# A change to a kernel

A Trainium2 kernel in Tile. Each change is traced through the code before it is run; then its result is given, and at the end why.

## The inputs

From the reference program:

~~~python
D_MODEL = 1024
BATCH = 1
SEQ = 512
DEPTH = 2
HEAD_DIM = 64
ROPE_THETA = 10000.0
EPS = 1e-6
NEG = -1e30
D_FF = 4 * D_MODEL
N_MEM = 256
MEM_HEADS = 4
NSA_HEADS = 12
NSA_KV_HEADS = 3
NSA_GQA = NSA_HEADS // NSA_KV_HEADS
CMP_BLOCK = 32
CMP_STRIDE = 16
CMP_HIDDEN = 256
SEL_BLOCK = 64
SEL_TOPK = 16
WINDOW = 512
NSA_Q_BLOCK = 32
SEL_FORCE = 1e9
DIL_PATTERNS = ((128, 1), (512, 4), (2048, 16))
N_DIL_GROUPS = 3
DIL_SLOTS = 8
DIL_Q_BLOCK = 64
N_A_LAYERS = DEPTH // 2
N_B_LAYERS = DEPTH - N_A_LAYERS
MEM_W = MEM_HEADS * HEAD_DIM
A_Q = NSA_HEADS * HEAD_DIM
A_KV = NSA_KV_HEADS * HEAD_DIM
A_GATES = 3 * NSA_HEADS
A_IN = A_Q + 6 * A_KV + MEM_W + A_GATES
A_OUT = A_Q + MEM_W
A_SPLITS = (A_Q, A_Q + A_KV, A_Q + 2 * A_KV, A_Q + 3 * A_KV, A_Q + 4 * A_KV, A_Q + 5 * A_KV, A_Q + 6 * A_KV, A_Q + 6 * A_KV + MEM_W)
B_Q = N_DIL_GROUPS * DIL_SLOTS * HEAD_DIM
B_IN = B_Q + MEM_W
B_OUT = DIL_SLOTS * HEAD_DIM + MEM_W
SHARED_KV = 2 * DIL_SLOTS * HEAD_DIM
~~~

The reference program's inputs, by name, type and shape:

~~~text
x: float32 [1, 512, 1024]
mem: float32 [1, 256, 1024]
attn_norm: float32 [2, 1024]
mlp_norm: float32 [2, 1024]
w_up: float32 [2, 1024, 4096]
w_down: float32 [2, 4096, 1024]
mem_norm: float32 [2, 1024]
w_mem_kv: float32 [2, 1024, 512]
mem_q_norm: float32 [2, 64]
mem_k_norm: float32 [2, 64]
a_w_in: float32 [1, 1024, 2212]
a_w_out: float32 [1, 1024, 1024]
a_q_norm: float32 [1, 64]
a_k_norm: float32 [1, 3, 64]
a_cmp_pos: float32 [1, 2, 32, 64]
a_cmp_w1: float32 [1, 2, 2048, 256]
a_cmp_b1: float32 [1, 2, 256]
a_cmp_w2: float32 [1, 2, 256, 64]
a_cmp_b2: float32 [1, 2, 64]
kv_norm: float32 [1024]
w_kv_shared: float32 [1024, 1024]
kv_k_norm: float32 [64]
b_w_in: float32 [1, 1024, 1792]
b_w_out: float32 [1, 768, 1024]
b_q_norm: float32 [1, 3, 64]
~~~

## The kernel

This version passes the check below. Parts that the changes do not touch are left out, as marked.

~~~python
from contextlib import ExitStack
import numpy as np
import concourse.bass as bass
import concourse.tile as tile
from concourse import mybir
F32 = mybir.dt.float32
F32R = mybir.dt.float32r
AF = mybir.ActivationFunctionType
ALU = mybir.AluOpType
AX = mybir.AxisListType
P = 128
D = 1024
S = 512
NB = 4
KT = 8
HD = 64
EPS = 1e-6
NMEM = 256
NEGM = -1e30
GV = ["attn0", "mlp0", "kv", "attn1", "mlp1", "mem0", "mem1"]
GR = ["aq", "ak1", "ak2", "ak0", "mq0", "mk0", "mq1", "mk1", "kk", "bq0", "bq1", "bq2", "b2k", "b2v"]
def bcast(ap, dim, n):
    a = [list(x) for x in ap.ap]
    a.insert(dim, [0, n])
    return bass.AP(tensor=ap.tensor, offset=ap.offset, ap=a)
def kpair(ki, hl):
    return ki[:, hl : hl + 2, :].rearrange("p t d -> p (t d)")
class K:
    def __init__(self, ctx, tc, ins, out):
# ... lines 30 to 50 stand in the diff
        nc = self.nc
        p = t.shape[0]
        shp = list(t.shape)
        ln = self.t("sm", shp)
        y0 = self.t("sm", shp)
        a = self.t("sm", shp)
        nc.scalar.activation(ln, t, AF.Ln)
        nc.scalar.activation(y0, ln, AF.Exp, scale=-0.5)
        nc.vector.tensor_tensor(out=a, in0=y0, in1=y0, op=ALU.mult)
        nc.vector.scalar_tensor_tensor(out=a, in0=a, scalar=-0.5, in1=t, op0=ALU.mult, op1=ALU.mult)
        nc.vector.scalar_tensor_tensor(out=out, in0=a, scalar=1.5, in1=y0, op0=ALU.add, op1=ALU.mult)
    def wload(self, src, lo="v"):
        nc = self.nc
        n = src.shape[-1]
        st = self.t("st", [P, n])
        nc.sync.dma_start(st, src)
        w = self.t("w", [P, 2, n], F32R)
        nc.scalar.activation(w[:, 0, :], st, AF.Copy)
        e = nc.vector if lo == "v" else nc.gpsimd
        e.tensor_tensor(out=w[:, 1, :], in0=st, in1=w[:, 0, :], op=ALU.subtract)
        return w
    def mm3(self, ps, lh, rh, start, stop):
        mm = self.nc.tensor.matmul
        mm(ps, lh[0], rh[0], start=start, stop=False)
        mm(ps, lh[0], rh[1], start=False, stop=False)
        mm(ps, lh[1], rh[0], start=False, stop=stop)
    def gcol(self, gname):
        g = self.t("gcur", [P, HD])
        self.nc.gpsimd.dma_start(g[:, 0:KT], self.ins["gv"][GV.index(gname)])
        return g
# ... lines 81 to 83 left out
        self.nc.gpsimd.dma_start(g, bass.AP(tensor=src.tensor, offset=src.offset, ap=[[0, P], [1, n * HD]]))
        return g
    def part(self, dst, src, g):
        nc = self.nc
        nc.scalar.activation(dst[:, 0], src, AF.Copy, scale=g)
        nc.vector.scalar_tensor_tensor(
            out=dst[:, 1], in0=src, scalar=g, in1=dst[:, 0], op0=ALU.mult, op1=ALU.subtract
        )
    def xg(self, x, gname):
        g = self.gcol(gname)
        out = []
        for k in range(KT):
            a = self.t("act", [P, 2, S], F32R)
            self.part(a, x[k], g[:, k : k + 1])
            out.append(a)
        return out
    def split(self, dst, src, hi="a"):
        nc = self.nc
        if hi == "a":
            nc.scalar.activation(dst[:, 0], src, AF.Copy)
# ... lines 104 to 129 stand in the diff
        nc.gpsimd.dma_start(self.cs, ins["cs"])
        self.ccm = self.c("ccm", [P, NB, 32])
        nc.gpsimd.dma_start(self.ccm, ins["ccm"])
        self.zc = self.c("zc", [P, 1])
        nc.gpsimd.dma_start(self.zc, ins["zc"])
        self.idr = self.c("idr", [P, P], F32R)
        nc.vector.tensor_copy(self.idr, self.idf)
        self.onr = self.c("onr", [P, P], F32R)
        o = self.t("tmp", [P, P])
        nc.vector.memset(o, 1.0)
        nc.vector.tensor_copy(self.onr, o)
        self.bm0 = self.c("bm0", [P, 256], F32R)
        self.bm12 = self.c("bm12", [P, 2, P], F32R)
# ... lines 143 to 148 left out
    def stats_bcast(self, want):
        nc = self.nc
        ps = self.ps(self.pO, [P, S])
        for k in range(KT):
            q = self.t("raw", [P, S])
            nc.scalar.activation(q, self.x[k], AF.Square)
            s = self.t("act", [P, 2, S], F32R)
            nc.vector.tensor_copy(s[:, 0, :], q)
            nc.gpsimd.tensor_tensor(out=s[:, 1, :], in0=q, in1=s[:, 0, :], op=ALU.subtract)
            nc.tensor.matmul(ps, self.onr, s[:, 0, :], start=k == 0, stop=False)
            nc.tensor.matmul(ps, self.onr, s[:, 1, :], start=False, stop=k == KT - 1)
        t = self.t("raw", [P, S])
        nc.vector.tensor_scalar(out=t, in0=ps, scalar1=1.0 / D, scalar2=EPS, op0=ALU.mult, op1=ALU.add)
        if want == "R2":
            r2 = self.t("raw", [P, S])
            nc.vector.reciprocal(out=r2, in_=t)
            return r2
        pt = self.ps(self.pT, [P, NB, 32])
        for b in range(NB):
            nc.tensor.transpose(pt[:, b, :], t[0:32, b * P : (b + 1) * P], self.idf[0:32, 0:32])
        return self.rcols(pt[:, :, 0])
# ... lines 170 to 179 left out
    def stats_rows(self, src, n):
# ... lines 181 to 183 left out
        for b in range(n):
            st = self.t("st", [P, D])
# ... lines 186 to 189 left out
    def normf(self, raw, nh, e, post=None):
# ... lines 191 to 201 left out
    def rope(self, G, cs):
        e = self.nc.gpsimd
        p, nh, _ = G.shape
        B = self.t("tmp", [p, nh, HD])
        h4 = lambda a: a.rearrange("p h (t d) -> p h t d", t=2)
        cb = lambda j: bcast(bcast(cs[:, j, :], 1, 2), 1, nh)
# ... lines 208 to 211 left out
    def mem_kv(self, l):
        nc, ins = self.nc, self.ins
        r, e = self.stats_rows(ins["mem"], 2)
        g = self.gcol(f"mem{l}")
        tiles = []
        for j in range(2):
            st = self.t("st", [P, 4, NMEM])
            nc.sync.dma_start(st, ins["memT"][j])
            for jj in range(2):
                a = self.t("act", [P, 2, 2, NMEM], F32R)
                for q in range(2):
                    k = j * 4 + jj * 2 + q
                    self.part(a[:, :, q, :], st[:, jj * 2 + q, :], g[:, k : k + 1])
                tiles.append(a)
        kf = self.t("memf", [P, 2, 2, 256])
        def evac(b, ps):
            nc.scalar.activation(kf[:, b, 1, :], ps[:, 256:512], AF.Copy, scale=r[:, b : b + 1])
            f = self.normf(ps[:, 0:256], 4, e[:, b : b + 1])
            nc.vector.tensor_tensor(
                out=kf[:, b, 0, :].rearrange("p (h d) -> p h d", d=HD),
                in0=ps[:, 0:256].rearrange("p (h d) -> p h d", d=HD), in1=bcast(f, 2, HD), op=ALU.mult,
            )
        stat = lambda k, b: [tiles[k // 2][:, h, k % 2, b * P : (b + 1) * P] for h in (0, 1)]
        self.proj(None, ins["w_mem"][l], 512, evac, blocks=2, stat=stat)
        return kf
    def mem_attn(self, l, kf, xg, wsrc, e):
        nc = self.nc
        q4 = [self.t("q4", [P, 2, S], F32R) for _ in range(2)]
        gq = self.grow(f"mq{l}")
        nc.vector.tensor_scalar(out=gq, in0=gq, scalar1=HD**-0.5, scalar2=None, op0=ALU.mult)
        def evac(b, ps):
            f = self.normf(ps, 4, e[:, b : b + 1])
            G = self.t("tmp", [P, 4, HD])
            nc.vector.tensor_tensor(
                out=G, in0=ps.rearrange("p (h d) -> p h d", d=HD), in1=bcast(gq[:, 0], 1, 4), op=ALU.mult
            )
            blk = slice(b * P, (b + 1) * P)
            self.q_out(G, f, [q4[0][:, :, blk], q4[1][:, :, blk]])
        self.proj(xg, wsrc, 256, evac, per=4)
        gk = self.grow(f"mk{l}", tag="gcur")
        kk = [self.t("k4", [P, 4, NMEM], F32R) for _ in range(2)]
        for b in range(2):
# ... lines 254 to 257 left out
            ki = self.t("qki", [P, 4, 3, HD], F32R)
# ... lines 259 to 265 left out
        for pr in range(2):
            O = self.ps(self.pO, [P, S])
            pTs = []
            for hp in range(2):
                h = pr * 2 + hp
                pT = self.t("pt4", [P, 2, S])
                for ih in range(2):
                    Sp = self.ps(self.pS, [P, 2, NMEM])
# ... lines 274 to 280 left out
                    p, sm = self.soft(Sp, 2, NMEM)
# ... lines 282 to 298 left out
            oT = self.t("act", [P, 2, S], F32R)
            self.split(oT, O)
            outs.append(oT)
        return outs
    def ksplit(self, ki, src):
        nc = self.nc
        nc.vector.tensor_copy(ki[:, :, 0, :], src)
        nc.vector.tensor_copy(ki[:, :, 2, :], src)
        nc.vector.tensor_tensor(out=ki[:, :, 1, :], in0=src, in1=ki[:, :, 0, :], op=ALU.subtract)
    def soft(self, Sp, nb, n):
        nc = self.nc
# ... lines 310 to 316 stand in the diff
    def pscale(self, p, c):
        self.nc.gpsimd.tensor_scalar(out=p, in0=p, scalar1=c, scalar2=1.0, op0=ALU.mult, op1=ALU.mult)
    def evT(self, dst, src):
        self.n += 1
        if self.n % 2:
            self.nc.vector.tensor_copy(dst, src)
        else:
            self.nc.scalar.activation(dst, src, AF.Copy)
    def q_out(self, t, f, dsts):
# ... lines 326 to 332 left out
        for j in range(0, nq, 4):
            n = min(4, nq - j)
            pt = self.ps(self.pT, [P, n, P])
            for h in range(n):
                nc.tensor.transpose(pt[:, h, :].bitcast(F32R), qi[:, j + h].rearrange("p t d -> p (t d)"), self.idr)
            for h in range(0, n, 2):
                d = dsts[(j + h) // 2]
                if callable(d):
                    d(pt[:, h : h + 2, :])
                else:
# ... lines 343 to 356 stand in the diff
        for b in range(NB):
            t = raw0[b]
            nc.vector.tensor_scalar(
                out=gt[:, b, :], in0=t[:, 384:420], scalar1=nr[:, b : b + 1], scalar2=80.0, op0=ALU.mult, op1=ALU.min
            )
            nc.scalar.activation(gt[:, b, :], gt[:, b, :], AF.Exp)
# ... lines 363 to 381 stand in the diff
        nc.gpsimd.dma_start(csc, ins["csc"])
        kc2s = [self.t("w", [P, 3 * S + 16]) for _ in range(2)]
        for kc2 in kc2s:
            nc.vector.memset(kc2[:, 3 * S - 1 :], 0.0)
        for j in range(3):
            pt = self.ps(self.pT, [P, S])
            for b in range(NB):
                nc.tensor.transpose(pt[:, b * P : (b + 1) * P], raw0[b][:, j * P : (j + 1) * P], self.idf)
# ... lines 390 to 395 left out
        for which in range(2):
            kc2 = kc2s[which]
            ps = self.ps(self.pacc, [96, 256])
            ws = [self.wload(ins["w_c1"][which, j]) for j in range(4)]
            for j in range(4):
                tbf = self.t("tmp", [P, 4, 96])
                src = bass.AP(
                    tensor=kc2.tensor, offset=kc2[:, 8 * j :].offset,
                    ap=[list(kc2.ap[0]), [2, 4], [S, 3], [16, 32]],
                )
                pj = pos[:, which, 4 * j : 4 * j + 4]
                nc.vector.tensor_tensor(
# ... lines 408 to 414 stand in the diff
                        ps, [tb[:, h, i, :] for h in (0, 1)],
                        [ws[j][:, h, i * 256 : (i + 1) * 256] for h in (0, 1)],
                        j == 0 and i == 0, j == 3 and i == 3,
                    )
            b1 = self.t("tmp", [96, 256])
            src = ins["b_c1"]
            nc.gpsimd.dma_start(b1, bass.AP(tensor=src.tensor, offset=src.offset + 256 * which, ap=[[0, 96], [1, 256]]))
            u = self.t("raw", [96, 256])
            nc.vector.tensor_tensor(out=u, in0=ps, in1=b1, op=ALU.add)
# ... lines 424 to 442 left out
            if which == 0:
# ... lines 444 to 449 left out
                G = self.t("tmp", [96, 1, HD])
# ... lines 451 to 454 left out
                ki = self.t("ki", [96, 1, 3, HD], F32R)
                self.ksplit(ki, G)
                pt = self.ps(self.pT, [P, 2, 96])
                for hl in (0, 1):
                    nc.tensor.transpose(pt[:, hl, :].bitcast(F32R), kpair(ki[:, 0], hl), self.idr[0:96, 0:96])
                nc.vector.tensor_copy(KC, pt)
            else:
# ... lines 462 to 477 stand in the diff
        v = self.t("x", [P, NB, 2, HD])
        gn = self.grow("aq", 3)
        nc.vector.tensor_scalar(out=gn[:, 0], in0=gn[:, 0], scalar1=HD**-0.5, scalar2=None, op0=ALU.mult)
        def evac(b, ps):
            nc.scalar.activation(v[:, b].rearrange("p a d -> p (a d)"), ps[:, 384:512], AF.Copy, scale=r[:, b : b + 1])
            f = self.normf(ps[:, 0:384], 6, e[:, b : b + 1])
            h6 = ps[:, 0:384].rearrange("p (h d) -> p h d", d=HD)
            t = self.t("tmp", [P, 6, HD])
            nc.vector.tensor_tensor(out=t[:, 0:4], in0=h6[:, 0:4], in1=bcast(gn[:, 0], 1, 4), op=ALU.mult)
            nc.vector.tensor_tensor(out=t[:, 4:6], in0=h6[:, 4:6], in1=gn[:, 1:3], op=ALU.mult)
            self.rope(t, self.cs[:, b])
            blk = slice(b * P, (b + 1) * P)
            self.q_out(t, f, [q4[0][:, :, blk], q4[1][:, :, blk]])
            ki = self.t("ki", [P, 2, 3, HD], F32R)
            self.ksplit(ki, t[:, 4:6])
            pt = self.ps(self.pT, [P, 2, 2, P])
            for hl in (0, 1):
                for br in (0, 1):
# ... lines 496 to 502 stand in the diff
            Sc = self.ps(self.pS, [P, 4, 32])
            for h in range(4):
                for hl in (0, 1):
                    nc.tensor.matmul(
                        Sc[:, h, :], q4[h // 2][:, h % 2, i * P : (i + 1) * P], KC[:, hl, g * 32 : (g + 1) * 32],
                        start=hl == 0, stop=hl == 1,
                    )
            s = self.t("tmp", [P, 4, 32])
            nc.vector.tensor_tensor(out=s, in0=Sc, in1=bcast(self.ccm[:, i, :], 1, 4), op=ALU.add)
# ... lines 512 to 518 left out
            gc = gt[:, i, :].rearrange("p (h b) -> p h b", b=3)[:, 4 * g : 4 * g + 4, 0]
            if i == 0:
                nc.vector.scalar_tensor_tensor(out=z, in0=z, scalar=self.zc, in1=gc, op0=ALU.mult, op1=ALU.mult)
            else:
                nc.vector.tensor_tensor(out=z, in0=z, in1=gc, op=ALU.mult)
            nc.gpsimd.tensor_tensor(out=s, in0=s, in1=bcast(z, 2, 32), op=ALU.mult)
            nc.tensor.transpose(pc[:, i * P : (i + 1) * P], s.rearrange("p h c -> p (h c)"), self.idf)
        nc.vector.tensor_copy(pcT, pc)
# ... lines 527 to 533 stand in the diff
                nj = 2 * half + 2
                for br in range(2):
                    for j in range(nj):
                        o = P if j == nj - 1 else 0
# ... lines 538 to 546 stand in the diff
        return outs
    def half_a(self, g, h, q, kk, half, gt):
        nc = self.nc
        if half == 0:
            t = self.t("pt4", [P, 2, 2, 256])
            out = [t[:, 0], t[:, 1]]
        else:
            out = [self.t("pt4", [P, 4, 256]) for _ in range(2)]
        for ii in range(2):
            i = half * 2 + ii
            n = (i + 1) * P
            blk = slice(i * P, (i + 1) * P)
            sm = self.t("sm2", [P, 2])
            if i <= 1:
                Sp = self.ps(self.pS, [P, 2, n])
# ... lines 562 to 564 left out
                Sb = [Sp[:, 0, :], Sp[:, 1, :]]
                nm = self.t("sm", [P, 2])
                nc.vector.tensor_reduce(out=nm, in_=Sp, axis=AX.X, op=ALU.max, negate=True)
                nms = [nm[:, 0:1], nm[:, 1:2]]
            else:
                Sb, nms = [], []
                for br in range(2):
                    Sp = self.ps(self.pS, [P, n])
                    for hl in (0, 1):
                        nc.tensor.matmul(Sp, q[:, blk], kk[hl][:, br, 0:n], start=hl == 0, stop=False)
                    nc.tensor.matmul(Sp[:, blk], self.idr, self.cm, start=False, stop=True)
                    nm = self.t("sm", [P, 1])
# ... lines 577 to 667 stand in the diff
                rw = ps[:, hf * 256 : (hf + 1) * 256]
                f = self.normf(rw, 4, e[:, b : b + 1])
                kh = kt[:, hf * 4 : hf * 4 + 4]
                nc.vector.tensor_tensor(
                    out=kh, in0=rw.rearrange("p (h d) -> p h d", d=HD), in1=bcast(gk[:, 0], 1, 4), op=ALU.mult
# ... lines 673 to 687 stand in the diff
        nc.vector.tensor_scalar(out=gq, in0=gq, scalar1=HD**-0.5, scalar2=None, op0=ALU.mult)
        def evac(b, ps):
            f = self.normf(ps, 6, e[:, b : b + 1])
            t = self.t("tmp", [P, 6, HD])
            nc.vector.tensor_tensor(
                out=t.rearrange("p (g s) d -> p g s d", s=2), in0=ps.rearrange("p (g s d) -> p g s d", s=2, d=HD),
                in1=bcast(gq, 2, 2), op=ALU.mult,
# ... lines 695 to 707 stand in the diff
            ki = self.t("ki", [P, 2, 3, HD], F32R)
            self.ksplit(ki, kn[b][:, 2 * sp : 2 * sp + 2, :])
            pt = self.ps(self.pT, [P, 2, 2, P])
            for s in range(2):
                for hl in (0, 1):
# ... lines 713 to 728 stand in the diff
        O1 = self.ps(self.pO, [P, S])
# ... lines 730 to 787 stand in the diff
            for s in range(2):
                nc.tensor.matmul(
                    O0[s * 64 : s * 64 + 64, j * P : j * P + n], vn[:, j, s * HD : (s + 1) * HD], pT0[s][:, j, 0:n],
                    start=j == 0, stop=j == NB - 1,
                )
        for r in range(4):
            for s in range(2):
                nc.tensor.matmul(
                    O1[s * 64 : s * 64 + 64, r * P : (r + 1) * P], vp[:, r, s * HD : (s + 1) * HD], pT1[s][:, r, :],
                    start=True, stop=True,
                )
        pt = self.ps(self.pT, [4, S])
# ... lines 800 to 806 stand in the diff
        s0 = self.t("stt", [P, NB, 4])
        nc.vector.tensor_copy(s0, pt)
        m = self.t("sm", [P, NB, 2])
        nc.vector.tensor_tensor(out=m, in0=s0[:, :, 0:2], in1=st1[:, :, 0:2], op=ALU.min)
        ee = self.t("sm", [P, 2, NB, 2])
        nc.vector.tensor_tensor(out=ee[:, 0], in0=m, in1=s0[:, :, 0:2], op=ALU.subtract)
        nc.vector.tensor_tensor(out=ee[:, 1], in0=m, in1=st1[:, :, 0:2], op=ALU.subtract)
        nc.scalar.activation(ee, ee, AF.Exp)
# ... lines 815 to 824 left out
        pt = self.ps(self.pT, [8, S])
# ... lines 826 to 829 left out
        rows = self.t("raw", [8, S], F32R)
        nc.vector.tensor_copy(rows, pt)
        acc = self.t("raw", [P, S])
        for w_, O in enumerate((O0, O1)):
            pc = self.ps(self.pT, [P, S])
            nc.tensor.matmul(pc, self.sel[:, w_, :], rows, start=True, stop=True)
            cb = self.t("raw", [P, S])
# ... lines 837 to 855 stand in the diff
        k = K(ctx, tc, ins, out)
        nc = tc.nc
        xd = k.dram.tile([KT, P, S], F32, name="xd")
        k.setup()
        k.layer_a()
        if stop != "a":
            k.mlp(0, xd)
# ... lines 863 to 869 left out
def constants():
    c = {}
    c["ident"] = np.eye(P, dtype=np.float32)
    q, kk = np.arange(P)[:, None], np.arange(P)[None, :]
    neg = lambda ok: np.where(ok, 0.0, NEGM).astype(np.float32)
    caus = neg(kk <= q)
    t = np.arange(S).reshape(NB, P).T[:, :, None]
    blk = np.arange(32)[None, None, :]
# ... lines 878 to 888 stand in the diff
            for s in range(2):
                sel[part * 4 + w * 2 + s, w, s * 64 : s * 64 + 64] = 1.0
    c["sel"] = sel
    inv = (10000.0 ** (-np.arange(32) / 32.0)).astype(np.float32)
    def cs(pos):
        ang = (pos.astype(np.float32)[:, None] * inv[None, :]).astype(np.float32).astype(np.float64)
        return np.stack([np.cos(ang), np.sin(ang)], axis=1).astype(np.float32)
    c["cs"] = np.ascontiguousarray(cs(np.arange(S)).reshape(NB, P, 2, 32).transpose(1, 0, 2, 3))
    c["csc"] = np.tile(cs(np.arange(32) * 16 + 31), (3, 1, 1))
    return c
def layout(inp):
# ... lines 900 to 908 left out
    gv = [a["attn_norm"][0], a["mlp_norm"][0], a["kv_norm"], a["attn_norm"][1], a["mlp_norm"][1],
# ... lines 910 to 922 left out
    q, kc, vc, ks, vs, kw, vw, qm, gl = np.split(wa, np.cumsum([768, 192, 192, 192, 192, 192, 192, 256])[:], axis=1)
    o["w_a0"] = ktiles(np.concatenate([kc, vc, gl], axis=1), 2)
# ... lines 925 to 929 left out
    o["w_am"] = ktiles(qm, 4)
    o["w_ao"] = mtiles(a["a_w_out"][0])
# ... lines 932 to 937 left out
    o["w_kv"] = np.stack([ktiles(wk[:, :512], 2), ktiles(wk[:, 512:], 2)])
    wb = a["b_w_in"][0]
    wq = wb[:, :1536].reshape(D, 3, 4, 2, HD)
    o["w_bq"] = np.stack([ktiles(ca(wq[:, :, s]).reshape(D, 384), 2) for s in range(4)])
    o["w_bm"] = ktiles(ca(wb[:, 1536:]), 4)
    o["w_bo"] = mtiles(a["b_w_out"][0])
# ... lines 944 to 953 left out
    ins = {
        k: nc.dram_tensor(f"in_{k}_dram", v.shape, mybir.dt.from_np(v.dtype), kind="ExternalInput").ap()
        for k, v in arrays.items()
    }
# ... lines 958 to 963 left out
~~~

## The check

Each version is built for the chip and then run in the instruction-level simulator with its race detector on. The run must end, and the outputs must be finite and agree with the reference within bounds. A version can fail by a data race, a semaphore race, a deadlock, NaN or inf, wrong values, a read of memory that it has not written, or a refusal by the build. The simulator fills memory that was never written with NaN and refuses most reads of bytes that still belong to an earlier tile. Tile gives a tile its slot at its first write; tiles of one tag take their slots in the order in which the code first writes them, while other ready work may be reordered; a deadlock over slots is found when the kernel is built.

## Change 1, to the kernel above

~~~diff
--- before.py
+++ after.py
@@ -30,21 +30,22 @@
         self.tc, self.nc, self.ins, self.out = tc, tc.nc, ins, out
         ps = lambda n, b: ctx.enter_context(tc.tile_pool(name=n, bufs=b, space=bass.MemoryType.PSUM))
         sb = lambda n, b: ctx.enter_context(tc.tile_pool(name=n, bufs=b))
-        self.pacc, self.pS, self.pT, self.pO = ps("acc", 2), ps("ps", 2), ps("pt", 2), ps("po", 2)
+        self.pacc, self.pS, self.pT, self.pO = ps("acc", 1), ps("ps", 3), ps("pt", 2), ps("po", 2)
         self.one = sb("one", 1)
         self.sb = sb("sb", 1)
         self.dram = ctx.enter_context(tc.tile_pool(name="dram", bufs=1, space=bass.MemoryType.DRAM))
         self.n = 0
+        self.lab = "s"
     BUFS = dict(
-        act=12, st=2, w=5, k4=4, q4=3, pt4=3, p4=2, raw=3, tmp=4, qki=2, ki=2, x=8, sm=10, sm2=6, memf=1,
-        gcur=1, gain=2, stt=4,
+        act=12, st=3, w=5, k4=4, q4=3, pt4=3, p2=6, raw=3, tmp=4, qki=2, ki=2, x=8, sm=10, sm2=6, memf=1,
+        gcur=1, gain=2, stt=4, vcb=1,
     )
     def t(self, tag, shape, dt=F32):
         self.n += 1
-        return self.sb.tile(shape, dt, name=f"{tag}_{self.n}", tag=tag, bufs=self.BUFS[tag])
+        return self.sb.tile(shape, dt, name=f"{self.lab}_{tag}_{self.n}", tag=tag, bufs=self.BUFS[tag])
     def ps(self, pool, shape, dt=F32):
         self.n += 1
-        return pool.tile(shape, dt, name=f"ps{self.n}", tag=pool.name)
+        return pool.tile(shape, dt, name=f"{self.lab}_{pool.name}_{self.n}", tag=pool.name)
     def c(self, name, shape, dt=F32):
         return self.one.tile(shape, dt, name=name)
     def rsqrt(self, t, out, n):
@@ -104,26 +105,44 @@
         else:
             nc.vector.tensor_copy(dst[:, 0], src)
         nc.vector.tensor_tensor(out=dst[:, 1], in0=src, in1=dst[:, 0], op=ALU.subtract)
-    def proj(self, xg, wsrc, n, evac, blocks=NB, per=2, stat=None):
-        ws = [self.wload(wsrc[j]) for j in range(KT // per)]
+    def proj(self, xg, wsrc, n, evac, blocks=NB, per=2, stat=None, wide=False, pool=None, lo="v"):
+        ws = []
+        if not stat:
+            stat = lambda k, b: [xg[k][:, h, b * P : (b + 1) * P] for h in (0, 1)]
+        def step(ps, k, b):
+            w = ws[k // per]
+            o = (k % per) * n
+            self.mm3(ps, stat(k, b), [w[:, h, o : o + n] for h in (0, 1)], k == 0, k == KT - 1)
+        if wide:
+            banks = [self.ps(self.pacc if b == 0 else self.pS, [P, n]) for b in range(blocks)]
+            for k in range(KT):
+                if k % per == 0:
+                    ws.append(self.wload(wsrc[k // per]))
+                for b in range(blocks):
+                    step(banks[b], k, b)
+            for b in range(blocks):
+                evac(b, banks[b])
+            return
+        for j in range(KT // per):
+            ws.append(self.wload(wsrc[j], lo[j % len(lo)]))
         for b in range(blocks):
-            ps = self.ps(self.pacc, [P, n])
+            ps = self.ps(pool or self.pacc, [P, n])
             for k in range(KT):
-                w = ws[k // per]
-                o = (k % per) * n
-                if stat:
-                    lh = stat(k, b)
-                else:
-                    lh = [xg[k][:, h, b * P : (b + 1) * P] for h in (0, 1)]
-                self.mm3(ps, lh, [w[:, h, o : o + n] for h in (0, 1)], k == 0, k == KT - 1)
+                step(ps, k, b)
             evac(b, ps)
     def setup(self):
         nc, ins = self.nc, self.ins
+        nc.scalar.preload_act_table_set("natural_log_exp_and_others")
         self.x = []
+        g = self.gcol("attn0")
+        self.xg0 = []
         for k in range(KT):
             x = self.t("x", [P, S])
-            nc.sync.dma_start(x, ins["xT"][k])
-            self.x.append(x)
+            nc.scalar.dma_start(x, ins["xT"][k])
+            a = self.t("act", [P, 2, S], F32R)
+            self.part(a, x, g[:, k : k + 1])
+            self.xg0.append(a)
+        self.x = [None] * KT
         self.idf = self.c("idf", [P, P])
         nc.gpsimd.dma_start(self.idf, ins["ident"])
         self.cs = self.c("cs", [P, NB, 2, 32])
@@ -310,7 +329,7 @@
         nm = self.t("sm", [P, nb])
         sm = self.t("sm2", [P, nb])
         nc.vector.tensor_reduce(out=nm, in_=Sp, axis=AX.X, op=ALU.max, negate=True)
-        p = self.t("p4", [P, nb, n])
+        p = self.t("p2", [P, nb, n])
         for b in range(nb):
             nc.scalar.activation(p[:, b, :], Sp[:, b, :], AF.Exp, bias=nm[:, b : b + 1], accum_out=sm[:, b : b + 1])
         return p, sm
@@ -343,14 +362,14 @@
                     nc.scalar.activation(d, pt[:, h : h + 2, :], AF.Copy)
     def layer_a(self):
         nc, ins = self.nc, self.ins
-        xg = self.xg(self.x, "attn0")
+        xg = self.xg0
         gt = self.c("gt", [P, NB, 36])
         raw0 = []
         def evac0(b, ps):
             t = self.t("x", [P, 420])
             nc.scalar.activation(t, ps, AF.Copy)
             raw0.append(t)
-        self.proj(xg, ins["w_a0"], 420, evac0)
+        self.proj(xg, ins["w_a0"], 420, evac0, wide=True)
         r, e = self.stats_rows(ins["xn"], NB)
         nr = self.c("nr", [P, NB])
         nc.vector.tensor_scalar(out=nr, in0=r, scalar1=-1.0, scalar2=None, op0=ALU.mult)
@@ -363,19 +382,23 @@
             nc.vector.tensor_scalar(out=gt[:, b, :], in0=gt[:, b, :], scalar1=1.0, scalar2=None, op0=ALU.add)
             nc.vector.reciprocal(out=gt[:, b, :], in_=gt[:, b, :])
             nc.scalar.activation(t[:, 0:384], t[:, 0:384], AF.Copy, scale=r[:, b : b + 1])
-        KC, VCB = self.compress(raw0)
-        kf = self.mem_kv(0)
-        om = self.mem_attn(0, kf, xg, ins["w_am"], e)
+        ga = self.proj_a(0, xg, r, e, self.pS)
+        KC, vc = self.compress(raw0)
         oT = []
         for g in range(3):
-            oT += self.group_a(g, xg, r, e, KC, VCB, gt)
+            oT += self.attn_a(g, *ga, KC, vc, gt)
+            if g < 2:
+                ga = self.proj_a(g + 1, xg, r, e, lo="gv")
+            if g == 0:
+                kf = self.mem_kv(0)
+        oT += self.mem_attn(0, kf, xg, ins["w_am"], e)
+        self.outpart(oT[:4], ins["w_ao"], ins["xT"], 0)
         self.kf1 = self.mem_kv(1)
-        self.outproj(oT + om, ins["w_ao"], ins["xT"])
+        self.outpart(oT[4:], ins["w_ao"], None, 4)
     def compress(self, raw0):
         nc, ins = self.nc, self.ins
         KC = self.c("KC", [P, 2, 96], F32R)
-        VCB = self.c("VCB", [P, 3, 2, P])
-        nc.vector.memset(VCB, 0.0)
+        vc = self.c("vc", [96, HD])
         pos = self.c("cpos", [P, 2, 16])
         nc.gpsimd.dma_start(pos, ins["cpos"])
         csc = self.c("csc", [96, 2, 32])
@@ -408,7 +431,7 @@
                     out=tbf.rearrange("p i (g c) -> p i g c", c=32), in0=src,
                     in1=bcast(bcast(pj, 2, 32), 2, 3), op=ALU.add,
                 )
-                tb = self.t("p4", [P, 2, 4, 96], F32R)
+                tb = self.t("pt4", [P, 2, 4, 96], F32R)
                 self.split(tb, tbf, "v")
                 for i in range(4):
                     self.mm3(
@@ -462,16 +485,9 @@
                 ps = self.ps(self.pacc, [96, HD])
                 for kt in range(2):
                     self.mm3(ps, [gT[:, h, kt, :] for h in (0, 1)], [w2[:, h, kt, :] for h in (0, 1)], kt == 0, kt == 1)
-                vc = self.t("sm2", [96, HD])
                 nc.vector.tensor_tensor(out=vc, in0=ps, in1=b2, op=ALU.add)
-                for g in range(3):
-                    for q in range(4):
-                        nc.scalar.activation(
-                            VCB[32 * q : 32 * q + 32, g, q // 2, (q % 2) * HD : (q % 2 + 1) * HD],
-                            vc[32 * g : 32 * g + 32, :], AF.Copy,
-                        )
-        return KC, VCB
-    def group_a(self, g, xg, r, e, KC, VCB, gt):
+        return KC, vc
+    def proj_a(self, g, xg, r, e, pool=None, lo="v"):
         nc, ins = self.nc, self.ins
         q4 = [self.t("q4", [P, 2, S], F32R) for _ in range(2)]
         kk = [self.t("k4", [P, 2, S], F32R) for _ in range(2)]
@@ -496,7 +512,16 @@
                     nc.tensor.transpose(pt[:, hl, br, :].bitcast(F32R), kpair(ki[:, br], hl), self.idr)
             for hl in (0, 1):
                 nc.vector.tensor_copy(kk[hl][:, :, blk], pt[:, hl])
-        self.proj(xg, ins["w_ag"][g], 512, evac)
+        self.proj(xg, ins["w_ag"][g], 512, evac, pool=pool, lo=lo)
+        return q4, kk, v
+    def attn_a(self, g, q4, kk, v, KC, vc, gt):
+        nc = self.nc
+        VCB = self.t("vcb", [P, 2, P])
+        nc.gpsimd.memset(VCB, 0.0)
+        for q in range(4):
+            nc.scalar.activation(
+                VCB[32 * q : 32 * q + 32, q // 2, (q % 2) * HD : (q % 2 + 1) * HD], vc[32 * g : 32 * g + 32, :], AF.Copy
+            )
         pc = self.ps(self.pO, [P, S])
         pcT = self.t("x", [P, S])
         for i in range(NB):
@@ -527,7 +552,6 @@
         outs = []
         for pr in range(2):
             O = self.ps(self.pO, [P, S])
-            nc.tensor.matmul(O, VCB[:, g, pr, :], pcT, start=True, stop=False)
             for half in range(2):
                 pTs = [self.half_a(g, pr * 2 + hp, q4[pr][:, hp, :], kk, half, gt) for hp in range(2)]
                 q0 = half * 256
@@ -538,9 +562,9 @@
                         for hp in range(2):
                             nc.tensor.matmul(
                                 O[hp * 64 : hp * 64 + 64, q0 + o : q0 + 256], v[:, j, br, :],
-                                pTs[hp][br][:, j, o:256], start=False,
-                                stop=br == 1 and j == nj - 1 and half == 1,
+                                pTs[hp][br][:, j, o:256], start=half == 0 and br == 0 and j == 0, stop=False,
                             )
+            nc.tensor.matmul(O, VCB[:, pr, :], pcT, start=False, stop=True)
             oT = self.t("act", [P, 2, S], F32R)
             self.split(oT, O)
             outs.append(oT)
@@ -577,91 +601,101 @@
                     nc.vector.tensor_reduce(out=nm, in_=Sp, axis=AX.X, op=ALU.max, negate=True)
                     Sb.append(Sp)
                     nms.append(nm)
-            p = self.t("p4", [P, 2, n])
+            if i <= 1:
+                pp = self.t("p2", [P, 2, n])
+                p = [pp[:, 0, :], pp[:, 1, :]]
+            else:
+                p = [self.t("p2", [P, n]) for _ in range(2)]
             for br in range(2):
-                nc.scalar.activation(p[:, br, :], Sb[br], AF.Exp, bias=nms[br], accum_out=sm[:, br : br + 1])
+                nc.scalar.activation(p[br], Sb[br], AF.Exp, bias=nms[br], accum_out=sm[:, br : br + 1])
             c = self.t("sm", [P, 2])
             nc.vector.reciprocal(out=c, in_=sm)
             o = (4 * g + h) * 3 + 1
             nc.vector.tensor_tensor(out=c, in0=c, in1=gt[:, i, o : o + 2], op=ALU.mult)
             for br in range(2):
-                self.pscale(p[:, br, :], c[:, br : br + 1])
+                self.pscale(p[br], c[:, br : br + 1])
             if i <= 1:
                 pt = self.ps(self.pT, [P, 2, i + 1, P])
                 for br in range(2):
                     for j in range(i + 1):
-                        nc.tensor.transpose(pt[:, br, j, :], p[:, br, j * P : (j + 1) * P], self.idf)
+                        nc.tensor.transpose(pt[:, br, j, :], p[br][:, j * P : (j + 1) * P], self.idf)
                 self.evT(t[:, :, 0 : i + 1, ii * P : (ii + 1) * P], pt)
             else:
                 for br in range(2):
                     pt = self.ps(self.pT, [P, i + 1, P])
                     for j in range(i + 1):
-                        nc.tensor.transpose(pt[:, j, :], p[:, br, j * P : (j + 1) * P], self.idf)
+                        nc.tensor.transpose(pt[:, j, :], p[br][:, j * P : (j + 1) * P], self.idf)
                     self.evT(out[br][:, 0 : i + 1, ii * P : (ii + 1) * P], pt)
         return out
-    def outproj(self, oT, wsrc, xsrc):
+    def outpart(self, oT, wsrc, xsrc, k0):
         nc = self.nc
         nk = len(oT)
         for m in range(KT):
-            w = self.wload(wsrc[m])
-            ps = self.ps(self.pacc, [P, S])
+            w = self.wload(wsrc[m][:, k0 * P : (k0 + nk) * P])
+            ps = self.ps(self.pacc if xsrc is not None else self.pS, [P, S])
             for k in range(nk):
                 self.mm3(
                     ps, [w[:, h, k * P : (k + 1) * P] for h in (0, 1)], [oT[k][:, h, :] for h in (0, 1)],
                     k == 0, k == nk - 1,
                 )
-            xo = self.t("st", [P, S])
-            nc.sync.dma_start(xo, xsrc[m])
-            self.x[m] = self.t("x", [P, S])
+            if xsrc is not None:
+                xo = self.t("st", [P, S])
+                nc.sync.dma_start(xo, xsrc[m])
+                self.x[m] = self.t("x", [P, S])
+            else:
+                xo = self.x[m]
             nc.vector.tensor_tensor(out=self.x[m], in0=ps, in1=xo, op=ALU.add)
     A_TAGS = ["k4", "k4", "k4", "k4", "q4", "q4", "pt4", "pt4"]
     def mlp(self, l, dst):
         nc, ins = self.nc, self.ins
         xg = self.xg(self.x, f"mlp{l}")
-        r2 = self.stats_bcast("R2")
+        r2 = None
         for q in range(4):
             a = []
             for j in range(8):
                 w = self.wload(ins["w_up"][l, q * 8 + j], "vg"[j % 2])
-                ps = self.ps(self.pacc, [P, S])
+                ps = self.ps(self.pS, [P, S])
                 for k in range(KT):
                     self.mm3(
                         ps, [w[:, h, k * P : (k + 1) * P] for h in (0, 1)], [xg[k][:, h, :] for h in (0, 1)],
                         k == 0, k == KT - 1,
                     )
-                u = self.t("p4", [P, 2, S])
-                nc.scalar.activation(u[:, 0, :], ps, AF.Relu)
-                nc.vector.scalar_tensor_tensor(
-                    out=u[:, 1, :], in0=ps, scalar=0.0, in1=u[:, 0, :], op0=ALU.max, op1=ALU.mult
-                )
+                u = self.t("p2", [P, S])
+                nc.scalar.activation(u, ps, AF.Relu)
+                nc.vector.scalar_tensor_tensor(out=u, in0=ps, scalar=0.0, in1=u, op0=ALU.max, op1=ALU.mult)
                 t = self.t(self.A_TAGS[j], [P, 2, S], F32R)
-                self.split(t, u[:, 1, :], "v")
+                self.split(t, u, "v")
                 a.append(t)
+                if r2 is None:
+                    r2 = self.stats_bcast("R2")
             for m in range(KT):
                 w = self.wload(ins["w_dn"][l, q * 8 + m], "vg"[m % 2])
-                ps = self.ps(self.pacc, [P, S])
+                ps = self.ps(self.pS, [P, S])
                 for j in range(8):
                     self.mm3(
                         ps, [w[:, h, j * P : (j + 1) * P] for h in (0, 1)], [a[j][:, h, :] for h in (0, 1)],
                         j == 0, j == 7,
                     )
-                y = self.t("tmp", [P, S])
+                y = self.t("p2", [P, S])
                 nc.vector.tensor_tensor(out=y, in0=ps, in1=r2, op=ALU.mult)
                 nc.vector.tensor_tensor(out=self.x[m], in0=self.x[m], in1=y, op=ALU.add)
                 if q == 3:
                     nc.sync.dma_start(dst[m], self.x[m])
     def layer_b(self, xd):
         nc, ins = self.nc, self.ins
-        r, e = self.stats_bcast("col")
         xk = self.xg(self.x, "kv")
+        st = []
         vd = self.dram.tile([S, 512], F32, name="vd")
         def evac_v(b, ps):
             t = self.t("raw", [P, 512])
-            nc.scalar.activation(t, ps, AF.Copy, scale=r[:, b : b + 1])
+            nc.scalar.activation(t, ps, AF.Copy, scale=st[0][:, b : b + 1])
             nc.gpsimd.dma_start(vd[b * P : (b + 1) * P, :], t)
         kn = []
         gk = self.grow("kk")
         def evac_k(b, ps):
+            if not st:
+                st.extend(self.stats_bcast("col"))
+            e = st[1]
             kt = self.t("x", [P, 8, HD])
             kn.append(kt)
             for hf in range(2):
@@ -673,15 +707,22 @@
                 )
                 self.rope(kh, self.cs[:, b])
                 nc.vector.tensor_tensor(out=kh, in0=kh, in1=bcast(f, 2, HD), op=ALU.mult)
-        self.proj(xk, ins["w_kv"][0], 512, evac_k)
-        self.proj(xk, ins["w_kv"][1], 512, evac_v)
+        self.proj(xk, ins["w_kv"][0], 512, evac_k, pool=self.pS)
+        self.proj(xk, ins["w_kv"][1], 512, evac_v, pool=self.pS)
         xg = self.xg(self.x, "attn1")
-        om = self.mem_attn(1, self.kf1, xg, ins["w_bm"], e)
-        oT = [self.pair_b(sp, xg, e, kn, vd) for sp in range(4)]
-        self.outproj(oT + om, ins["w_bo"], xd)
+        e = st[1]
+        oT = []
+        pb = self.proj_b(0, xg, e)
+        for sp in range(4):
+            oT.append(self.attn_b(sp, pb, kn, vd))
+            if sp < 3:
+                pb = self.proj_b(sp + 1, xg, e)
+        oT += self.mem_attn(1, self.kf1, xg, ins["w_bm"], e)
+        self.outpart(oT[:3], ins["w_bo"], xd, 0)
+        self.outpart(oT[3:], ins["w_bo"], None, 3)
     def perm(self, ap):
-        return ap.rearrange("p (a b r) -> p r b a", r=4, b=4)
-    def pair_b(self, sp, xg, e, kn, vd):
+        return ap.rearrange("p (u r) -> p r u", r=4)
+    def proj_b(self, sp, xg, e):
         nc, ins = self.nc, self.ins
         q4 = [self.t("q4", [P, 2, S], F32R) for _ in range(3)]
         gq = self.grow("bq0", 3)
@@ -695,13 +736,13 @@
             )
             self.rope(t, self.cs[:, b])
             def permuted(q):
-                def put(pt):
-                    for s in range(2):
-                        d = q[:, s, :].rearrange("p (r b a) -> p r b a", b=4, a=32)[:, :, :, 8 * b : 8 * b + 8]
-                        nc.vector.tensor_copy(d, self.perm(pt[:, s, :]))
-                return put
+                d = q.rearrange("p s (r u) -> p s r u", r=4)[:, :, :, 32 * b : 32 * b + 32]
+                return lambda pt: nc.vector.tensor_copy(d, pt.rearrange("p s (u r) -> p s r u", r=4))
             self.q_out(t, f, [q4[0][:, :, b * P : (b + 1) * P], permuted(q4[1]), permuted(q4[2])])
-        self.proj(xg, ins["w_bq"][sp], 384, evac)
+        self.proj(xg, ins["w_bq"][sp], 384, evac, pool=self.pS if sp == 0 else None, lo="gv")
+        return q4
+    def attn_b(self, sp, q4, kn, vd):
+        nc = self.nc
         kn4 = [self.t("k4", [P, 2, S], F32R) for _ in range(2)]
         kp4 = [self.t("k4", [P, 2, S], F32R) for _ in range(2)]
         for b in range(NB):
@@ -713,16 +754,13 @@
                     nc.tensor.transpose(pt[:, s, hl, :].bitcast(F32R), kpair(ki[:, s], hl), self.idr)
             for s in range(2):
                 nc.scalar.activation(kn4[s][:, :, b * P : (b + 1) * P], pt[:, s], AF.Copy)
-                for hl in (0, 1):
-                    d = kp4[s][:, hl, :].rearrange("p (r b a) -> p r b a", b=4, a=32)[:, :, :, 8 * b : 8 * b + 8]
-                    nc.vector.tensor_copy(d, self.perm(pt[:, s, hl, :]))
+                d = kp4[s].rearrange("p t (r u) -> p t r u", r=4)[:, :, :, 32 * b : 32 * b + 32]
+                nc.vector.tensor_copy(d, pt[:, s].rearrange("p t (u r) -> p t r u", r=4))
         vn = self.t("x", [P, NB, P])
         cols = slice(sp * P, (sp + 1) * P)
         nc.sync.dma_start(vn, vd[:, cols].rearrange("(b p) c -> p b c", p=P))
         vp = self.t("x", [P, NB, P])
-        vr = vd[:, cols].rearrange("(a b r) c -> b a r c", r=4, b=4)
-        for b in range(4):
-            nc.sync.dma_start(vp[b * 32 : (b + 1) * 32], vr[b])
+        nc.sync.dma_start(vp, vd[:, cols].rearrange("(u r) c -> u r c", r=4))
         st0 = self.t("stt", [P, NB, 4])
         st1 = self.t("stt", [P, NB, 4])
         O0 = self.ps(self.pO, [P, S])
@@ -730,58 +768,70 @@
         pT0, pT1 = [], []
         for s in range(2):
             t0 = self.t("pt4", [P, NB, 256])
-            for i in range(NB):
-                j0 = max(i - 1, 0)
-                n = (i - j0 + 1) * P
-                Sp = self.ps(self.pS, [P, n])
-                for hl in (0, 1):
-                    nc.tensor.matmul(
-                        Sp, q4[0][:, s, i * P : (i + 1) * P], kn4[s][:, hl, j0 * P : j0 * P + n],
-                        start=hl == 0, stop=False,
+            t0f = t0.rearrange("p j q -> p (j q)")
+            for ih in range(2):
+                sizes = [P, 256] if ih == 0 else [256, 256]
+                Sp = self.ps(self.pS, [P, sum(sizes)])
+                o = 0
+                for ii in range(2):
+                    i, n = 2 * ih + ii, sizes[ii]
+                    for hl in (0, 1):
+                        nc.tensor.matmul(
+                            Sp[:, o : o + n], q4[0][:, s, i * P : (i + 1) * P],
+                            kn4[s][:, hl, (i + 1) * P - n : (i + 1) * P], start=ii == 0 and hl == 0, stop=False,
+                        )
+                    nc.tensor.matmul(Sp[:, o : o + n], self.idr, self.bm0[:, 256 - n :], start=False, stop=ii == 1)
+                    o += n
+                nm = st0[:, 2 * ih : 2 * ih + 2, s]
+                if ih:
+                    nc.vector.tensor_reduce(
+                        out=nm, in_=Sp.rearrange("p (i k) -> p i k", i=2), axis=AX.X, op=ALU.max, negate=True
                     )
-                nc.tensor.matmul(Sp, self.idr, self.bm0[:, 256 - n :], start=False, stop=True)
-                p = self.t("p4", [P, n])
-                nc.vector.tensor_reduce(out=st0[:, i, s : s + 1], in_=Sp, axis=AX.X, op=ALU.max, negate=True)
-                nc.scalar.activation(
-                    p, Sp, AF.Exp, bias=st0[:, i, s : s + 1], accum_out=st0[:, i, 2 + s : 3 + s]
-                )
-                pt = self.ps(self.pT, [P, n // P, P])
-                for jj in range(n // P):
-                    nc.tensor.transpose(pt[:, jj, :], p[:, jj * P : (jj + 1) * P], self.idf)
-                if i == 0:
-                    self.evT(t0[:, 0, 0:P], pt[:, 0, :])
                 else:
-                    d = bass.AP(
-                        tensor=t0.tensor, offset=t0[:, i - 1, P:].offset,
-                        ap=[list(t0.ap[0]), [P, 2], [1, P]],
+                    nc.vector.tensor_reduce(out=nm[:, 0:1], in_=Sp[:, 0:P], axis=AX.X, op=ALU.max, negate=True)
+                    nc.vector.tensor_reduce(out=nm[:, 1:2], in_=Sp[:, P:], axis=AX.X, op=ALU.max, negate=True)
+                p = self.t("p2", [P, sum(sizes)])
+                o = 0
+                for ii in range(2):
+                    i, n = 2 * ih + ii, sizes[ii]
+                    nc.scalar.activation(
+                        p[:, o : o + n], Sp[:, o : o + n], AF.Exp, bias=nm[:, ii : ii + 1],
+                        accum_out=st0[:, i, 2 + s : 3 + s],
                     )
-                    self.evT(d, pt)
+                    o += n
+                pt = self.ps(self.pT, [P, o])
+                for jj in range(o // P):
+                    nc.tensor.transpose(pt[:, jj * P : (jj + 1) * P], p[:, jj * P : (jj + 1) * P], self.idf)
+                self.evT(t0f[:, ih * 384 : ih * 384 + o], pt)
             pT0.append(t0)
             t1 = self.t("pt4", [P, NB, P])
-            for r in range(4):
-                blk = slice(r * P, (r + 1) * P)
-                Sp = self.ps(self.pS, [P, 2, P])
-                for g in range(2):
-                    for hl in (0, 1):
-                        nc.tensor.matmul(
-                            Sp[:, g, :], q4[1 + g][:, s, blk], kp4[s][:, hl, blk],
-                            start=g == 0 and hl == 0, stop=False
-                        )
-                nc.tensor.matmul(Sp, self.idr, self.bm12, start=False, stop=True)
-                p = self.t("p4", [P, 2, P])
+            pt = self.ps(self.pT, [P, NB, P])
+            for rh in range(2):
+                Sp = self.ps(self.pS, [P, 2, 2, P])
+                for rr in range(2):
+                    blk = slice((2 * rh + rr) * P, (2 * rh + rr + 1) * P)
+                    for g in range(2):
+                        for hl in (0, 1):
+                            nc.tensor.matmul(
+                                Sp[:, rr, g, :], q4[1 + g][:, s, blk], kp4[s][:, hl, blk],
+                                start=rr == 0 and g == 0 and hl == 0, stop=False,
+                            )
+                nc.tensor.matmul(Sp, self.idr, bcast(self.bm12, 1, 2), start=False, stop=True)
+                nm = st1[:, 2 * rh : 2 * rh + 2, s]
                 nc.vector.tensor_reduce(
-                    out=st1[:, r, s : s + 1], in_=Sp.rearrange("p g k -> p (g k)"), axis=AX.X, op=ALU.max, negate=True
+                    out=nm, in_=Sp.rearrange("p r g k -> p r (g k)"), axis=AX.X, op=ALU.max, negate=True
                 )
-                nc.scalar.activation(
-                    p.rearrange("p g k -> p (g k)"), Sp.rearrange("p g k -> p (g k)"), AF.Exp,
-                    bias=st1[:, r, s : s + 1], accum_out=st1[:, r, 2 + s : 3 + s],
-                )
-                nc.gpsimd.tensor_tensor(out=p[:, 0, :], in0=p[:, 0, :], in1=p[:, 1, :], op=ALU.add)
-                if r % 2 == 0:
-                    pt = self.ps(self.pT, [P, 2, P])
-                nc.tensor.transpose(pt[:, r % 2, :], p[:, 0, :], self.idf)
-                if r % 2:
-                    self.evT(t1[:, r - 1 : r + 1, :], pt)
+                p = self.t("p2", [P, 2, 2, P])
+                for rr in range(2):
+                    r = 2 * rh + rr
+                    nc.scalar.activation(
+                        p[:, rr].rearrange("p g k -> p (g k)"), Sp[:, rr].rearrange("p g k -> p (g k)"), AF.Exp,
+                        bias=nm[:, rr : rr + 1], accum_out=st1[:, r, 2 + s : 3 + s],
+                    )
+                nc.gpsimd.tensor_tensor(out=p[:, :, 0, :], in0=p[:, :, 0, :], in1=p[:, :, 1, :], op=ALU.add)
+                for rr in range(2):
+                    nc.tensor.transpose(pt[:, 2 * rh + rr, :], p[:, rr, 0, :], self.idf)
+            self.evT(t1, pt)
             pT1.append(t1)
         for j in (0, 2, 1, 3):
             n = min(2, NB - j) * P
@@ -800,7 +850,7 @@
         for b in range(NB):
             nc.tensor.transpose(pt[:, b * P : (b + 1) * P], st0[:, b, :], self.idf)
         row = self.t("raw", [4, S])
-        nc.vector.tensor_copy(row.rearrange("p (r b a) -> p r b a", b=4, a=32), self.perm(pt))
+        nc.vector.tensor_copy(row.rearrange("p (r u) -> p r u", r=4), self.perm(pt))
         pt = self.ps(self.pT, [P, NB, 4])
         for r_ in range(NB):
             nc.tensor.transpose(pt[:, r_, :], row[:, r_ * P : (r_ + 1) * P], self.idf[0:4, 0:4])
@@ -837,19 +887,17 @@
             nc.scalar.activation(cb, pc, AF.Copy)
             if w_ == 0:
                 nc.vector.tensor_tensor(
-                    out=acc.rearrange("p (r b a) -> p r b a", b=4, a=32), in0=self.perm(O),
-                    in1=cb.rearrange("p (r b a) -> p r b a", b=4, a=32), op=ALU.mult,
+                    out=acc.rearrange("p (r u) -> p r u", r=4), in0=self.perm(O),
+                    in1=cb.rearrange("p (r u) -> p r u", r=4), op=ALU.mult,
                 )
             else:
                 nc.vector.tensor_tensor(out=cb, in0=O, in1=cb, op=ALU.mult)
                 nc.vector.tensor_tensor(out=acc, in0=acc, in1=cb, op=ALU.add)
         oT = self.t("act", [P, 2, S], F32R)
-        ap = acc.rearrange("p (r b a) -> p a b r", b=4, a=32)
-        nc.vector.tensor_copy(oT[:, 0, :].rearrange("p (a b r) -> p a b r", b=4, r=4), ap)
-        nc.vector.tensor_tensor(
-            out=oT[:, 1, :].rearrange("p (a b r) -> p a b r", b=4, r=4), in0=ap,
-            in1=oT[:, 0, :].rearrange("p (a b r) -> p a b r", b=4, r=4), op=ALU.subtract,
-        )
+        ap = acc.rearrange("p (r u) -> p u r", r=4)
+        nat = lambda a: a.rearrange("p (u r) -> p u r", r=4)
+        nc.vector.tensor_copy(nat(oT[:, 0, :]), ap)
+        nc.vector.tensor_tensor(out=nat(oT[:, 1, :]), in0=ap, in1=nat(oT[:, 0, :]), op=ALU.subtract)
         return oT
 def build(tc, ins, out, stop=None):
     with ExitStack() as ctx:
@@ -878,11 +926,8 @@
     c["ccm"] = neg((16 * blk + 31 <= t) & (blk < 31))
     c["zc"] = (np.arange(P)[:, None] >= 31).astype(np.float32)
     c["bm0"] = np.concatenate([neg(kk >= q), caus], axis=1)
-    b_, a_ = np.arange(P) // 32, np.arange(P) % 32
-    tt = 4 * b_ + 16 * a_
-    ok1 = tt[None, :] <= tt[:, None]
-    ok2 = ok1 & (b_[None, :] == b_[:, None])
-    c["bm12"] = np.stack([neg(ok1), neg(ok2)], axis=1)
+    ok2 = (kk <= q) & (kk % 4 == q % 4)
+    c["bm12"] = np.stack([caus, neg(ok2)], axis=1)
     sel = np.zeros((8, 2, P), np.float32)
     for w in range(2):
         for part in range(2):
~~~

### Trace

Step 1. The hunks in order.
- Pools: acc 2→1 bank, ps 2→3, pt 2, po 2. `p4` becomes `p2=6`, `st` 2→3, `vcb=1` is new. `act=12`, `w=5`, `q4=3`, `k4=4` stay. Names gain a label.
- `proj`: a wide form over 1+3 banks, a pool choice, and an engine choice for the low part.
- `setup`: table preload, x loads on the scalar queue, and `xg0` (8 `act` tiles) built there.
- `soft`: tag `p2`.
- `layer_a`: order is now proj_a(0), compress, attn_a(0), proj_a(1), mem_kv(0), attn_a(1), proj_a(2), attn_a(2), mem_attn(0), outpart, mem_kv(1), outpart.
- `compress` returns `vc`; `tb` moves to `pt4`. `attn_a` builds VCB per group, and the VCB matmul moves to the end of O.
- `half_a`: p tiles split. `outproj` becomes `outpart` in two sums.
- `mlp`: bank pool, `p2` tiles, later statistics. `layer_b`: statistics inside evac_k, mem_attn last.
- `perm`, `vp`, `bm12`: new layouts for the dilated groups; `t0f` and `t1` are written in larger pieces.

Step 2. PSUM space: 1+3+2+2 = 8 banks of 2 KiB. The wide projection takes one pacc bank and three pS banks, and 420 fp32 = 1680 B fits each. Evacuations follow all eight k. Nothing between them asks for a fifth bank.

Step 3. Does O still accumulate properly with VCB last? Half 0, br 0, j 0 has o=0 and start=True on columns 0:256, once for partitions 0-63 and once for 64-127. Each clears the bank's bits in its own two quadrants only. At j=1, columns 128:256 add. Half 1, j=0 writes 256:512 with clear bits and overwrites. By the end all 512 columns are set in all quadrants, so `matmul(O, VCB[:, pr, :], pcT, start=False, stop=True)` adds. This is the PSUM rule of the Trainium skill; it holds.

Step 4. `t0f` indices. ih=0 writes flat 0:384 as (key 0,q0), (key 0,q1), (key 1,q1). ih=1 writes 384:896 as (1,q2), (2,q2), (2,q3), (3,q3). The reader takes `pT0[s][:, j, 0:n]`, flat 256j onward: key j for q j, then q j+1. These agree; j=3 reads only 128. Keys for i=2 are 128:384, and the mask slice for n=128 is the causal half.

Step 5. The permutation. Token 4u+r goes to column 128r+u. Block b covers u = 32b..32b+31, matching `32 * b : 32 * b + 32`. Causality is u_k ≤ u_q, and stride 16 means equal u mod 4, as `kk % 4 == q % 4` says. `vp` puts u on partitions with r inside. `acc` and `nat` undo it. The broadcast mask has shape [P,2,2,P], equal to Sp. Values agree.

Step 6. SBUF, in bytes per partition from visible shapes: act 49152, st 12288, w 40960, k4 16384, q4 12288, pt4 12288, p2 12288, raw 6144, tmp 6144, qki 6144, ki 3072, x 16384, sm about 640, sm2 about 200, memf 4096, gcur 256, gain 1536, stt 256, vcb 1024: about 201544. Constants come to about 8700. The sum is near 210250 against about 212800. It fits on the printed lines; shapes in the omitted lines could move it. No refusal is shown.

Step 7. Slots of `act`, 12 in all. Question: who holds them when mem_kv(0) runs? `xg0` has 8 tiles. Their readers are the wide projection of `w_a0`, proj_a(0), proj_a(1), proj_a(2) and the projection in `self.mem_attn(0, kf, xg, ins["w_am"], e)`. The last two stand after mem_kv(0) in the code. So 8 are held.
attn_a(0) writes `oT = self.t("act", [P, 2, S], F32R)` for pr 0 and 1, and these are read first by `self.outpart(oT[:4], ...)`. So 10 are held.
mem_kv(0) then makes four more: `a = self.t("act", [P, 2, 2, NMEM], F32R)` for j, jj in 2×2. Tiles 0 and 1 take slots 11 and 12. Tile 2 has none.

Step 8. Can tile 2 wait harmlessly while other work runs ahead and frees an `xg0` tile? In the old order something like this happened: xg 8, om 2, group 0's 2 made 12, and group 1's outputs could wait in their two po banks while group 2's projection finished with `xg`. The new case needs proj_a(2) and then mem_attn's projection to finish first.
Both need `w` tiles. mem_kv(0) calls `self.proj(None, ins["w_mem"][l], 512, evac, blocks=2, stat=stat)` with per=2, so four `wload` calls. Their writes do not depend on the `act` tiles, and in tag order they precede proj_a(2)'s. They take 4 of 5 `w` slots.
They are freed only after block 1. Block 0 at k=4 reads `tiles[k // 2]` = tile 2, which is unwritten. So block 0 stops at k=3, and none of the four is freed, since each is read again in block 1.
proj_a(2) also loads four `w` tiles, and its block 0 reads all four before any can be freed. One slot is left, so its second `w` tile waits for mem_kv(0)'s matmuls.

Step 9. The cycle: act tile 2 of mem_kv(0) → release of an `xg0` tile → mem_attn(0)'s projection and proj_a(2) → a `w` slot → mem_kv(0) block 1 → act tile 2. The other holders, group 0's `oT`, are released by outpart, which computes with `wload` tiles still later in `w` order. No member has another exit. An omitted use of `act` in compress could only add pressure.

Step 10. Remaining places, briefly. attn_a(1) would need two more `act` slots as well, with the same holders. In `layer_b`, xk's eight tiles retire after the two kv projections, before xg's eight are all needed; nothing in that conflicts. `u` in mlp is updated in place elementwise at the same addresses. `preload_act_table_set` is a new builder call whose body is not visible.

Step 11. Weighing: arithmetic, masks and PSUM bits hold. The space sum is tight but fits as printed. The slot cycle over `act` and `w` holds on every schedule, since tag order is fixed, and it is met when the kernel is built. The forecast is a deadlock in mem_kv(0), with a space refusal as the lesser possibility.

Verdict before the run: it deadlocks (chance of passing: 7 in 100).

### Result

The version deadlocked.

~~~text
DeadlockException: Deadlock detected!
Tile s_gcur_978_3715 (needed by I-3716, InstDMACopy from kernel.py::85) is waiting for a slot of tag 'gcur' of pool 'sb' (bufs=1); all of that tag's slots are held by s_gcur_451_1871.
Tile s_vcb_740_2901 (needed by I-2902, InstMemset from kernel.py::520) is waiting for a slot of tag 'vcb' of pool 'sb' (bufs=1); all of that tag's slots are held by s_vcb_483_2002.
Tile s_act_456_1887 (needed by I-1888, InstActivation from kernel.py::89) is waiting for a slot of tag 'act' of pool 'sb' (bufs=12); all of that tag's slots are held by s_act_11_101, s_act_13_106, s_act_15_111, s_act_17_116, s_act_289_1288, s_act_373_1535, s_act_3_81, s_act_453_1875, s_act_454_1880, s_act_5_86, s_act_7_91, s_act_9_96.
Tile s_gain_1481_6753 (needed by I-6754, InstDMACopy from kernel.py::85) is waiting for a slot of tag 'gain' of pool 'sb' (bufs=2); all of that tag's slots are held by s_gain_675_2594, s_gain_929_3490.
Tile s_acc_475_1960 (needed by I-1961, InstMatmult from kernel.py::75) is waiting for a slot of tag 'acc' of pool 'acc' (bufs=1); all of that tag's slots are held by s_acc_467_1918.
Tile s_ps_498_2073 (needed by I-2074, InstMatmult from kernel.py::531) is waiting for a slot of tag 'ps' of pool 'ps' (bufs=3); all of that tag's slots are held by s_ps_486_2010, s_ps_490_2031, s_ps_494_2052.
Tile s_st_682_2612 (needed by I-2613, InstDMACopy from kernel.py::67) is waiting for a slot of tag 'st' of pool 'sb' (bufs=3); all of that tag's slots are held by s_st_455_1885, s_st_678_2602, s_st_680_2607.
Tile s_w_679_2604 (needed by I-2605, InstActivation from kernel.py::69) is waiting for a slot of tag 'w' of pool 'sb' (bufs=5); all of that tag's slots are held by s_w_460_1900, s_w_462_1905, s_w_464_1910, s_w_466_1915, s_w_677_2599.
If the tiles on a line above must be live at the same time, raise bufs= for their tag or give some of them another tag.
  line 1004, in kernel: with tile.TileContext(nc) as tc:
~~~

## Trying a fix

Steps 7 to 9 found it: `s_act_456` is the third tile of mem_kv(0), 12 slots held by eight `xg0`, `s_act_289`, `s_act_373`, `s_act_453` and `s_act_454`; `s_w_679` waits behind four mem_kv weights. The repair runs mem_kv(0) before any `oT` exists: 8 + 4 = 12.

~~~diff
--- before.py
+++ after.py
@@ -385,4 +385,5 @@
         ga = self.proj_a(0, xg, r, e, self.pS)
         KC, vc = self.compress(raw0)
+        kf = self.mem_kv(0)
         oT = []
         for g in range(3):
@@ -390,6 +391,4 @@
             if g < 2:
                 ga = self.proj_a(g + 1, xg, r, e, lo="gv")
-            if g == 0:
-                kf = self.mem_kv(0)
         oT += self.mem_attn(0, kf, xg, ins["w_am"], e)
         self.outpart(oT[:4], ins["w_ao"], ins["xT"], 0)
~~~

mem_kv(0) gets its four `act` tiles beside `xg0` and returns them before group 0 writes `oT`. Groups 0 and 1 then fill 12 slots. Group 2's two outputs wait in both `po` banks until mem_attn(0)'s projection releases `xg0`; that projection needs only `w`, `acc`, `q4` and small tiles, which group 2 frees without its `oT`. Space is unchanged. Left-out lines and later phases, which the deadlock hid, are the risk. Chance of passing: 80 in 100.

The patched version passed the check.

The run confirms that the build ends and the outputs agree; the patched version was not run on a chip. The patch cures the fault for the check. It gives up the place of `mem_kv(0)` behind `proj_a(1)`. Two phrases of the forecast are too strong: the projection also needs `st` tiles, from `st = self.t("st", [P, n])`, and a bank of `pt`, from `pt = self.ps(self.pT, [P, n, P])`, and group 0's first `oT` needs one returned `act` slot, not all four.

## Why change 1 failed

The rule of order comes from the statement on slots under the check: a tag's tiles take slots in code order; by the notes on Tile, a tile's release, which frees its slot, depends on all its accessors. Before the change, `mem_kv(0)` stood ahead of every group and of `mem_attn(0)`, so its four `act` tiles came in slot order behind the eight of `xg` and ahead of every output, and fitted beside those eight.

On a chip. The build stops while the instructions are being ordered, so no program exists and nothing reaches a chip.

The trace in hindsight. The forecast was right. Steps 7 and 8 decided it and hold: the count of `act` holders, and the `w` slots pinned by `mem_kv(0)`. Step 6 summed the printed shapes and left open what the left-out lines might add; its doubt about space, the lesser possibility, is settled for this check, since the patched version keeps the same pools and builds. Step 9's aside about left-out `act` uses in `compress` did not matter. Step 10's doubt about `preload_act_table_set` is settled for this check by the pass.

To carry over. When a change moves a block that needs several slots of a shared tag between producers and consumers of long-lived tiles of that tag, count the live tiles at the new place, and check whether the work that would release them needs slots, of that tag or another, that the moved block holds or must be given first.
